# A change to a kernel

A Trainium2 kernel in raw Bass. Each change is traced through the code before it is run; then its result is given, and at the end why.

## The inputs

From the reference program:

~~~python
D_MODEL = 1024
BATCH = 1
SEQ = 512
DEPTH = 1
DEC_BATCH = 8
DEC_SEQ = 4
PAST_LEN = 4096
PAGE_SIZE = 128
HEAD_DIM = 64
Q_BLOCK = 128
NSA_HEADS = 8
NSA_KV_GROUPS = 2
NSA_HPG = NSA_HEADS // NSA_KV_GROUPS
CMP_LEN = 32
CMP_STRIDE = 16
CMP_HIDDEN = 2 * HEAD_DIM
SLC_LEN = 64
SLC_TOPN = 16
SLC_Q_BLOCK = 64
NSA_WIN = 512
FORCE_BONUS = 1.0e4
RWKV_HEADS = 8
RWKV_W = RWKV_HEADS * HEAD_DIM
R_DECAY = 64
R_ICLR = 64
R_GATE = 128
SHIFT_W = 3 * RWKV_W + R_DECAY + R_ICLR + R_GATE
GN_EPS = 64e-5
DIL_CONFIGS = ((128, 1), (512, 4), (2048, 16))
DIL_HPG = 4
DIL_HEADS = DIL_HPG * len(DIL_CONFIGS)
DIL_W = DIL_HEADS * HEAD_DIM
FF_HIDDEN = -(-8 * D_MODEL // (3 * 256)) * 256
NSA_Q = NSA_HEADS * HEAD_DIM
NSA_KV = 2 * NSA_KV_GROUPS * HEAD_DIM
NSA_GATE = 3 * NSA_HEADS
IN_SPLITS = (NSA_Q, NSA_KV, NSA_KV, NSA_KV, NSA_GATE, SHIFT_W, DIL_W, DIL_W, DIL_W, 3 * D_MODEL)
IN_W = sum(IN_SPLITS)
DEEPNORM_ALPHA = (2 * DEPTH) ** 0.25
DEEPNORM_BETA = (8 * DEPTH) ** -0.25
~~~

The reference program's inputs, by name, type and shape:

~~~text
x_prompt: float32 [1, 512, 1024]
x_sample: float32 [8, 4, 1024]
cache_nsa_cmp: float32 [1, 320, 2, 2, 128, 64]
cache_nsa_slc: float32 [1, 320, 2, 2, 128, 64]
cache_nsa_win: float32 [1, 8, 2, 2, 512, 64]
state_rwkv: float32 [1, 8, 8, 64, 64]
state_rwkv_shift: float32 [1, 8, 1, 1792]
cache_dil0: float32 [1, 8, 2, 4, 128, 64]
cache_dil1: float32 [1, 8, 2, 4, 512, 64]
cache_dil2: float32 [1, 8, 2, 4, 2048, 64]
page_table: int32 [8, 32]
c_prompt: float32 [1, 1024]
c_sample: float32 [8, 1024]
w_ada: float32 [1, 1024, 6144]
b_ada: float32 [1, 6144]
w_in: float32 [1, 1024, 8472]
phi_w1: float32 [1, 2, 32, 64, 128]
phi_pe: float32 [1, 2, 32, 64]
phi_w2: float32 [1, 2, 128, 64]
rw_mu: float32 [1, 1792]
rw_w0: float32 [1, 512]
rw_w2: float32 [1, 64, 512]
rw_a0: float32 [1, 512]
rw_a2: float32 [1, 64, 512]
rw_g2: float32 [1, 128, 512]
rw_kk: float32 [1, 512]
rw_ka: float32 [1, 512]
rw_rk: float32 [1, 8, 64]
rw_gn_g: float32 [1, 512]
rw_gn_b: float32 [1, 512]
w_br_a: float32 [1, 512, 1024]
w_br_b: float32 [1, 512, 1024]
w_br_c: float32 [1, 256, 1024]
w_o: float32 [1, 1024, 1024]
ln1_g: float32 [1, 1024]
ln1_b: float32 [1, 1024]
ln2_g: float32 [1, 1024]
ln2_b: float32 [1, 1024]
w_ffn1: float32 [1, 1024, 5632]
w_ffn2: float32 [1, 2816, 1024]
~~~

## The kernel

This version passes the check below. Parts that the changes do not touch are left out, as marked.

~~~python
import math
from contextlib import ExitStack
import numpy as np
import concourse.bass as bass
from concourse import mybir
P = 128
D = 1024
KD = D // P
SEQ = 512
DB, DT = 8, 4
NS = DB * DT
NT = SEQ + NS
HN = NT // 2
HD = 64
# ... lines 15 to 20 left out
FF = 2816
# ... lines 22 to 26 left out
NC_P = (SEQ - 32) // 16 + 1
NC_S = (PAST + DT - 32) // 16 + 1
# ... lines 29 to 66 left out
        self.eng, self.sem, self.n = eng, sem, 0
# ... lines 68 to 88 left out
        sem, sb, ps = (f(nc, ctx, "ada") for f in (sem_maker, sb_maker, ps_maker))
# ... lines 90 to 98 left out
        loaded = sem("loaded")
# ... lines 100 to 126 left out
            def _(act):
                act.wait_ge(loaded, NLOAD)
                nc.scalar.activation(c9[:, :], c9[:, :], ACT.Silu).then_inc(silu, 1)
# ... lines 130 to 187 left out
def split_high(eng, hi, x):
    return eng.tensor_copy(hi, x)
def split_low(eng, lo, x, hi):
    return eng.tensor_tensor(lo, x, hi.bitcast(F32), ALU.subtract)
# ... lines 192 to 197 left out
def in_projection(nc, a, m):
# ... lines 199 to 201 left out
    with ExitStack() as ctx:
        sem, sb, ps = (f(nc, ctx, "inp") for f in (sem_maker, sb_maker, ps_maker))
# ... lines 204 to 209 left out
        hsplit, wsplit, ch, done, evac, stored = sem("hsplit"), sem("wsplit"), sem("ch"), sem("done"), sem("evac"), [sem(f"st{i}") for i in range(4)]
        last = {g: n for n, (g, *_) in enumerate(tiles)}
        w_r = a["w_in"][0].rearrange("(k p) n -> p k n", p=P)
        with nc.Block() as block:
            @block.sync
            def _(sp):
                for g, (c, n, _) in enumerate(groups):
                    if g >= NW:
                        sp.wait_ge(wsplit, last[g - NW] + 1)
                    sp.dma_start(w[:, g % NW, :, 0:n], w_r[:, :, c:c + n]).then_inc(wl[g % NW], 16)
            @block.tensor
            def _(pe):
                for n, (g, j, t, rows) in enumerate(tiles):
                    pe.wait_ge(wsplit, n + 1)
                    if n >= 4:
                        pe.wait_ge(evac, n - 3)
                    for k in range(KD):
                        if n == 0:
                            pe.wait_ge(hsplit, k + 1)
                        i = split_product(pe, acc[0:rows, n % 4], (wh[:, n % 3, k, 0:rows], wl_[:, n % 3, k, 0:rows]),
                                          (hh[:, k], hl[:, k]), k == 0, k == KD - 1)
                    i.then_inc(done, 1)
            @block.vector
            def _(dve):
                c = Chain(dve, ch)
                for k in range(KD):
                    c(split_high(dve, hh[:, k], m["hT"][:, k]))
                    split_low(dve, hl[:, k], m["hT"][:, k], hh[:, k]).then_inc(hsplit, 1)
                for n, (g, j, t, rows) in enumerate(tiles):
                    if j == 0:
                        dve.wait_ge(wl[g % NW], 16 * (g // NW + 1))
                    if n >= 3:
                        dve.wait_ge(done, n - 2)
                    x = w[:, g % NW, :, j * P:j * P + rows]
                    c(split_high(dve, wh[:, n % 3, :, 0:rows], x))
                    split_low(dve, wl_[:, n % 3, :, 0:rows], x, wh[:, n % 3, :, 0:rows]).then_inc(wsplit, 1)
            @block.scalar
            def _(act):
                for n, (g, j, t, rows) in enumerate(tiles):
                    act.wait_ge(done, n + 1)
                    if n >= 4:
                        act.wait_ge(stored[n % 4], 16 * (n // 4))
                    nc.scalar.activation(halves(o[0:rows, n % 4, :]), acc[0:rows, n % 4, :, 0:HN], ACT.Copy).then_inc(evac, 1)
                    act.wait_ge(evac, n + 1)
                    act.dma_start(a["PT"][t * P:t * P + rows, :], o[0:rows, n % 4, :]).then_inc(stored[n % 4], 16)
                for s in range(4):
                    act.wait_ge(stored[s], 16 * len(range(s, len(tiles), 4)))
def token_major(nc, a, m):
    fgroups = [(i, min(4, len(TM_TILES) - i)) for i in range(0, len(TM_TILES), 4)]
    work = [(t, i, n) for t in range(5) for i, n in fgroups]
    with ExitStack() as ctx:
        sem, sb, ps = (f(nc, ctx, "tok") for f in (sem_maker, sb_maker, ps_maker))
# ... lines 262 to 269 left out
        loaded, turned, kept, pturned, pkept, sig = (
            sem(s) for s in ("loaded", "turned", "kept", "pturned", "pkept", "sig"))
        out = m["shift_rows_out"]
        rows = lambda t: P if t < 4 else NS
        with nc.Block() as block:
            @block.sync
            def _(sp):
                for i, t in enumerate(TM_TILES):
                    sp.dma_start(ft[:, i, :], a["PT"][t * P:(t + 1) * P, :]).then_inc(loaded, 16)
                t = TILE0["pb"] * P
                sp.dma_start(pt[:, :, :], a["PT"][t:t + SHIFT_W, SEQ - 1:NT].rearrange("(n p) t -> p n t", p=P)).then_inc(loaded, 16)
                t = TILE0["ga"] * P
                sp.dma_start(gt[:, :], a["PT"][t:t + 24, :]).then_inc(loaded, 16)
# ... lines 283 to 301 left out
            def _(dve):
                dve.wait_ge(pturned, 1)
                dve.tensor_copy(gate[:, 0:4, :], pp[:, 0, 0:P].rearrange("p (t c) -> p t c", t=4)[:, :, 0:24])
                dve.tensor_copy(gate[0:NS, 4, :], pp[0:NS, 0, P:P + 24]).then_inc(pkept, 1)
                for g in range(4):
                    n = min(512, SHIFT_W - g * 512)
                    dve.wait_ge(pturned, g + 2)
                    dve.tensor_copy(pbs[:, g * 512:g * 512 + n], pp[0:NS + 1, (g + 1) % 4, 0:n]).then_inc(pkept, 1)
                for w, (t, i0, n) in enumerate(work):
                    dve.wait_ge(turned, w + 1)
                    dve.tensor_copy(tok[0:rows(t), t, i0 * P:(i0 + n) * P], tp[0:rows(t), w % 4, 0:n * P]).then_inc(kept, 1)
            @block.scalar
            def _(act):
# ... lines 315 to 327 left out
                for t in range(5):
                    act.dma_start(a["TM"][t * P:t * P + rows(t), :], tok[0:rows(t), t, :]).then_inc(out, 16)
                n_out += 5
                act.wait_ge(out, 16 * n_out)
def new_cache_rows(sp, a, out):
    n = 0
    TM = a["TM"]
# ... lines 335 to 338 left out
    for g, (win, _) in enumerate(DIL):
# ... lines 340 to 344 left out
    for b in range(DB):
        rows = TM[SEQ + b * DT:SEQ + (b + 1) * DT]
        for name, col in (("cmp", 0), ("slc", 256), ("win", 512)):
            o = a[f"o_{name}_s"][0, b]
            w = o.shape[2]
            sp.dma_start(o.rearrange("v g t d -> t (v g) d")[w - DT:w],
                         rows[:, col:col + 256].rearrange("t (c d) -> t c d", d=HD)).then_inc(out, 16)
            n += 1
        for g, (win, _) in enumerate(DIL):
            for v in range(2):
                col = TM_COL["kc" if v == 0 else "vc"] + g * 256
                sp.dma_start(a[f"o_dil{g}_s"][0, b, v].rearrange("h t d -> t h d")[win - DT:win],
                             rows[:, col:col + 256].rearrange("t (c d) -> t c d", d=HD)).then_inc(out, 16)
# ... lines 358 to 360 left out
def shift_caches(sp, a, copied):
    n = 0
    for name, w, heads, cut in (("win", 512, 4, 4), ("dil0", 128, 8, 1), ("dil1", 512, 8, 4), ("dil2", 2048, 8, 28)):
        src = a["cache_nsa_win" if name == "win" else f"cache_{name}"][0].rearrange("b v h t d -> (b v h) (t d)")
        dst = a[f"o_{name}_s"][0].rearrange("b v h t d -> (b v h) (t d)")
        src, dst = src[:, DT * HD:], dst[:, 0:(w - DT) * HD]
        sp.dma_start(dst.rearrange("r (c n) -> r c n", c=cut), src.rearrange("r (c n) -> r c n", c=cut)).then_inc(copied, 16)
# ... lines 368 to 380 left out
        sem, sb, ps = (f(nc, ctx, "rw") for f in (sem_maker, sb_maker, ps_maker))
# ... lines 382 to 392 left out
def rwkv_elementwise(nc, a, m, pb, xm, cum, masks, gam, kk, kp, bb, r, k, v, gate, bonus):
    prm = m["prm"]
    with ExitStack() as ctx:
        sem, sb, ps = (f(nc, ctx, "rwe") for f in (sem_maker, sb_maker, ps_maker))
# ... lines 397 to 406 left out
        loaded, sht, ch, ach, z_in, z, zout, sqr, kkn, kkn2, bin_, bsum, exps, dqt, dqc, stored, cums, cumd, vdone, xmd = (sem(s) for s in (
            "loaded", "sht", "ch", "ach", "z_in", "z", "zout", "sqr", "kkn", "kkn2", "bin", "bsum", "exps", "dqt", "dqc", "stored", "cums", "cumd", "vdone", "xmd"))
        with nc.Block() as block:
            @block.sync
            def _(sp):
                t = TILE0["pb"] * P
                sp.dma_start(pb[:, :, :], a["PT"][t:t + SHIFT_W, :].rearrange("(n p) t -> p n t", p=P)).then_inc(loaded, 16)
                sp.dma_start(shs[:, :], a["state_rwkv_shift"][0].rearrange("b o w -> (b o) w")).then_inc(loaded, 16)
                sp.dma_start(w2[0:64, :], a["rw_w2"][0]).then_inc(loaded, 16)
                sp.dma_start(w2[64:128, :], a["rw_a2"][0]).then_inc(loaded, 16)
                sp.dma_start(g2[:, :], a["rw_g2"][0]).then_inc(loaded, 16)
                sp.dma_start(masks[:, :, :], a["c_masks"].rearrange("l p q -> p l q")).then_inc(loaded, 16)
                sp.wait_ge(dqc, 6)
                sp.dma_start(a["DQ"], dq[:, :, :]).then_inc(stored, 16)
                sp.wait_ge(stored, 16)
# ... lines 422 to 452 left out
            def _(act):
# ... lines 454 to 456 left out
                for n in range(12):
                    which, t = n // 4, n % 4
                    act.wait_ge(z, n + 1)
                    src = acc[:, n % 4, :, 0:HN]
# ... lines 461 to 528 left out
class SampleRecurrence:
    HR = HD // 2
    HH = HR // 2
    def __init__(self, nc, a, m, pb, xm, sem, sb):
        self.a, self.out = a, m["sample_state_out"]
        flat = lambda x: x.rearrange("p n t -> p (n t)")
        self.S = flat(m["oaT"][:, :, :])[:, 0:self.HR * HD].rearrange("p (i j) -> p i j", j=HD)
# ... lines 536 to 543 left out
        self.loaded, self.ch, self.done, self.back = (sem(s) for s in ("sloaded", "sch", "sdone", "sback"))
        self.n_loads = 0
    def load(self, sp):
        st, HR = self.a["state_rwkv"][0].rearrange("b h i j -> (b h) i j"), self.HR
        for ih in range(2):
            sp.dma_start(self.S[ih * 64:ih * 64 + 64], st[:, ih * HR:(ih + 1) * HR, :]).then_inc(self.loaded, 16)
            for b in range(DB):
                p0 = ih * 64 + b * 8
                rows = self.a["DQ"][b * DT:(b + 1) * DT]
                for t in range(DT):
                    sp.dma_start(self.q[t][p0:p0 + 8], rows[t, 0:5].rearrange("q (h d) -> h q d", h=8)).then_inc(self.loaded, 16)
                sp.dma_start(self.vs[p0:p0 + 8], rows[:, 5, :].rearrange("t (h d) -> h t d", h=8)[:, :, ih * HR:(ih + 1) * HR]).then_inc(self.loaded, 16)
        self.n_loads = 2 + 2 * DB * (DT + 1)
    def step(self, pool, c, t):
# ... lines 558 to 576 left out
        if t == DT - 1:
            pool.sem_inc(self.done, 1)
# ... lines 579 to 595 left out
def rwkv_chunks(nc, a, m, pb, xm, kk, kp, bb, r, k, v, cum, masks, gam):
    NL = 6
    STRICT, INCL, LOW0 = 6, 7, 8
    with ExitStack() as ctx:
        sem, sb, ps = (f(nc, ctx, "rwc") for f in (sem_maker, sb_maker, ps_maker))
# ... lines 601 to 610 left out
        S = sb("S", [P, 4, HD])
# ... lines 612 to 621 left out
        ch, turned, tkept, prod, pkept, lvx, xk, lvy, lvk, masked, x1, x1k, u, uk, od, ok, sd, sk, fin, fink, s0, akd, akk, osp, oadd = (
            sem(s) for s in ("ch", "turned", "tkept", "prod", "pkept", "lvx", "xk", "lvy", "lvk", "masked", "x1", "x1k",
# ... lines 624 to 626 left out
        at = lambda h: (slice((h % 2) * 64, (h % 2) * 64 + 64), h // 2)
# ... lines 628 to 630 left out
        with nc.Block() as block:
            @block.sync
            def _(sp):
                sample.load(sp)
                new_cache_rows(sp, a, m["token_rows_out"])
                shift_caches(sp, a, m["copied"])
                sample.store(sp)
            @block.tensor
            def _(pe):
                for n, src in enumerate((bb, kp, v)):
                    for t in range(4):
                        w = n * 4 + t
                        if w >= 4:
                            pe.wait_ge(tkept, w - 3)
# ... lines 645 to 648 left out
                pe.wait_ge(tkept, 12)
# ... lines 650 to 728 left out
            def _(pool):
                c = Chain(pool, sample.ch)
                pool.memset(S[:, :, :], 0.0).then_inc(s0, 1)
                for t in range(DT):
                    sample.step(pool, c, t)
            @block.vector
            def _(dve):
                c_ = Chain(dve, ch)
                for n, dst in enumerate((bt, kt, vt)):
                    for t in range(4):
                        w = n * 4 + t
                        dve.wait_ge(turned, w + 1)
                        dve.tensor_copy(dst[:, t, :], pp[:, w % 4 // 2, w % 2]).then_inc(tkept, 1)
                mask = lambda n: masks[:, n:n + 1, :].to_broadcast([P, 8, P])
                eye = m["ident"][:, :].unsqueeze(1).to_broadcast([P, 8, P])
                for t in range(5):
# ... lines 745 to 778 left out
                    for c in (2 * s, 2 * s + 1):
                        cb = slice((c % 2) * 64, (c % 2) * 64 + 64)
# ... lines 781 to 799 left out
            def _(act):
                for c in range(NCH):
                    act.wait_ge(osp, c + 1)
                    nc.scalar.activation(m["obT"][:, :, c * CH:(c + 1) * CH], pOs.rearrange("p (f c) -> p f c", f=4), ACT.Copy).then_inc(ok, 1)
                act.wait_ge(fink, 1)
                act.dma_start(a["o_rwkv_p"][0, 0].rearrange("h i j -> i h j"), so[:, :, :]).then_inc(out, 16)
                act.wait_ge(out, 16)
def rwkv_norm(nc, a, m, gate, bonus):
    o, prm = m["obT"], m["prm"]
    with ExitStack() as ctx:
        sem, sb, ps = (f(nc, ctx, "rwn") for f in (sem_maker, sb_maker, ps_maker))
# ... lines 811 to 813 left out
        ch, mean, cen, var, std = (sem(s) for s in ("ch", "mean", "cen", "var", "std"))
        with nc.Block() as block:
            @block.tensor
            def _(pe):
                for t in range(4):
                    head_sums(pe, acc[:, t], m["headones"][:, :], o[:, t]).then_inc(mean, 1)
                for t in range(4):
                    pe.wait_ge(cen, t + 1)
                    head_sums(pe, acc[:, t], m["headones"][:, :], sq[:, t]).then_inc(var, 1)
            @block.scalar
            def _(act):
                for t in range(4):
                    act.wait_ge(var, t + 1)
                    nc.scalar.activation(halves(sq[:, t]), acc[:, t, :, 0:HN], ACT.Sqrt, bias=eps[:, :], scale=1.0 / HD).then_inc(std, 1)
            @block.vector
            def _(dve):
                c = Chain(dve, ch)
# ... lines 831 to 843 left out
def debug(nc, a, m, name, n):
    if "dbg" in a:
        sem = nc.alloc_semaphore("dbgs" + name)
        with nc.Block() as block:
            @block.sync
            def _(sp):
                dbg = bass.AP(tensor=a["dbg"].tensor, offset=0, ap=[[n, P], [1, n]])
                v = m[name][:, :, :] if len(m[name].shape) == 3 else m[name][:, :, :, :].rearrange("p a b c -> p (a b) c")
                sp.dma_start(dbg, v.rearrange("p a b -> p (a b)")[:, 0:n]).then_inc(sem, 16)
                sp.wait_ge(sem, 16)
def compress(nc, a, m):
# ... lines 855 to 857 left out
    rows = lambda s: P if s < DB else SEQ // 16
    nwin = lambda s: NC_S if s < DB else NC_P
    tmark, n = [], 0
    for s, c in work:
        tmark.append(n)
# ... lines 863 to 881 stand in the diff
        with nc.Block() as block:
            @block.sync
# ... lines 884 to 895 stand in the diff
                pool.wait_ge(idx, 5)
                src = a["cache_nsa_cmp"][0].rearrange("n v g (c l) d -> (n v g c) (l d)", l=16)
# ... lines 898 to 907 stand in the diff
            def _(pe):
                pe.wait_ge(loaded, 80)
                pe.transpose(pK[:, 0, 0:32], per[:, :], m["ident"][0:32, 0:32]).then_inc(pet, 1)
                pe.wait_ge(pek, 1)
                for v in range(2):
                    for c in range(16):
                        i = pe.matmul(pH[:, 0, v:v + 1], w1[:, v, c, :], peT[:, v * 16 + c:v * 16 + c + 1], start=(c == 0), stop=(c == 15))
                i.then_inc(hcd, 1)
                pe.wait_ge(hck, 1)
                def turn(w):
# ... lines 918 to 923 left out
                    k = tmark[w]
                    for h in range(nhalf(s)):
                        for kq in range(2):
                            if k >= 4:
# ... lines 928 to 934 stand in the diff
                def hidden(w):
                    s, c = work[w]
# ... lines 937 to 946 stand in the diff
                    v, g = c // 2, c % 2
                    pe.wait_ge(act_, w + 1)
                    if w >= 2:
                        pe.wait_ge(ok, w - 1)
                    nw = nwin(s)
                    if v == 0:
                        i = pe.matmul(pK[g * HD:(g + 1) * HD, w % 2, 0:nw], w2[:, 0, :], hid[:, w % 2, 0:nw], start=True, stop=True)
                    else:
                        for h in range(nhalf(s)):
                            n = min(P, nw - h * P)
# ... lines 957 to 967 left out
            def _(act):
                act.wait_ge(hck, 1)
                for w, (s, c) in enumerate(work):
                    act.wait_ge(hd, w + 1)
                    if w >= 2:
                        act.wait_ge(od, w - 1)
                    nc.scalar.activation(hid[:, w % 2, 0:nwin(s)], pH[:, w % 2, 0:nwin(s)], ACT.Gelu_apprx_tanh,
                                         bias=hc[:, c // 2:c // 2 + 1]).then_inc(act_, 1)
            @block.vector
            def _(dve):
                ch = Chain(dve, ix)
                dve.wait_ge(loaded, 80)
                ch(dve.tensor_scalar(pt[:, :], pt[:, :], 32.0, None, ALU.mult))
                ch(dve.tensor_tensor(pt[:, :], pt[:, :], lane[:, 0:1].to_broadcast([P, 2 * DB]), ALU.add))
                for c in range(4):
                    dve.tensor_scalar(m["idx"][:, c, :], pt[:, :], float(8 * c), None, ALU.add).then_inc(idx, 1)
                dve.wait_ge(idx, 4)
# ... lines 985 to 992 stand in the diff
                        dve.wait_ge(hd, w - 1)
                    k = tmark[w]
# ... lines 995 to 1002 stand in the diff
                    v, g = c // 2, c % 2
                    dve.wait_ge(od, w + 1)
                    nw = nwin(s)
                    if v == 0:
                        gp = slice(g * HD, (g + 1) * HD)
                        dve.tensor_copy(m["kcT"][gp, s, 0:nw], pK[gp, w % 2, 0:nw]).then_inc(ok, 1)
                    else:
                        for h in range(nhalf(s)):
                            n = min(P, nw - h * P)
# ... lines 1012 to 1020 left out
def layer_norm_t(nc, a, m, tag, xin, out_tokens=None, gain="ln1"):
    prm = m["prm"]
    with ExitStack() as ctx:
        sem, sb, ps = (f(nc, ctx, tag) for f in (sem_maker, sb_maker, ps_maker))
# ... lines 1025 to 1030 left out
        pT = ps("pT", [P, 2, 512])
        ch, o1, summed, cen, var, std, ready, turned, kept = (sem(s) for s in (
            "ch", "o1", "summed", "cen", "var", "std", "ready", "turned", "kept"))
        stored = [m["y_out0"], m["y_out1"]]
        work = [(t, h) for t in range(5) for h in range(2)] if out_tokens else []
        rows = lambda t: P if t < 4 else NS
        with nc.Block() as block:
            @block.tensor
            def _(pe):
# ... lines 1040 to 1049 left out
                for w, (t, h) in enumerate(work):
# ... lines 1051 to 1054 left out
                    for j in range(4):
                        i = pe.transpose(pT[0:rows(t), w % 2, j * P:(j + 1) * P], xin[:, 4 * h + j, t * P:t * P + rows(t)], m["ident"][:, :])
                    i.then_inc(turned, 1)
            @block.scalar
            def _(act):
                act.wait_ge(var, KD)
                nc.scalar.activation(halves(sq[:, 0]), acc[:, 1, :, 0:HN], ACT.Sqrt, bias=eps[:, :], scale=1.0 / D).then_inc(std, 1)
                if work:
                    for w, (t, h) in enumerate(work):
                        act.wait_ge(kept, w + 1)
                        if t < 4:
                            dst = a[out_tokens[0]][0, t * P:(t + 1) * P, h * 512:(h + 1) * 512]
                        else:
                            dst = a[out_tokens[1]].rearrange("b t d -> (b t) d")[:, h * 512:(h + 1) * 512]
                        act.dma_start(dst, y[0:rows(t), w % 2, :]).then_inc(stored[w % 2], 16)
                    for s in range(2):
                        act.wait_ge(stored[s], 16 * (len(work) // 2))
            @block.vector
            def _(dve):
                c = Chain(dve, ch)
# ... lines 1075 to 1089 left out
                for w, (t, h) in enumerate(work):
# ... lines 1091 to 1093 left out
                    dve.tensor_copy(y[0:rows(t), w % 2, :], pT[0:rows(t), w % 2, :]).then_inc(kept, 1)
# ... lines 1095 to 1102 left out
def merge(nc, a, m):
    BR = (("w_br_a", "oaT", 4), ("w_br_b", "obT", 4), ("w_br_c", "ocT", 2))
    with ExitStack() as ctx:
        sem, sb, ps = (f(nc, ctx, "mrg") for f in (sem_maker, sb_maker, ps_maker))
# ... lines 1107 to 1113 left out
        loaded, wol, sig, done, used, ch, out, oused = (sem(s) for s in ("loaded", "wol", "sig", "done", "used", "ch", "out", "oused"))
        gl = [sem(f"g{i}") for i in range(2)]
        with nc.Block() as block:
            @block.sync
            def _(sp):
                at = 0
                for name, _, n in BR:
                    sp.dma_start(wb[:, at:at + n, :], a[name][0].rearrange("(k p) n -> p k n", p=P)).then_inc(loaded, 16)
# ... lines 1122 to 1131 left out
            def _(act):
                for n in range(KD):
                    act.wait_ge(gl[n % 2], 48 * (n // 2 + 1))
                    nc.scalar.activation(gt[:, 3 * (n % 2):3 * (n % 2) + 3, :], gt[:, 3 * (n % 2):3 * (n % 2) + 3, :], ACT.Sigmoid).then_inc(sig, 1)
            @block.tensor
            def _(pe):
                pe.wait_ge(loaded, 48)
                for n in range(KD):
                    at = 0
# ... lines 1141 to 1161 left out
            def _(dve):
                c = Chain(dve, ch)
                for n in range(KD):
# ... lines 1165 to 1170 left out
                    dve.sem_inc(used, 1)
                    dve.wait_ge(done, w + 2)
                    c(dve.tensor_tensor(halves(t2[:, :]), ac(w + 1), g(1), ALU.mult))
                    dve.sem_inc(used, 1)
# ... lines 1175 to 1179 left out
                for n in range(KD):
                    dve.wait_ge(out, n + 1)
                    gated_residual(dve, c, m["xT"], n, acc[:, n % 4, :, 0:HN], m["modT"], 2 * KD, t1[:, :])
                    dve.sem_inc(oused, 1)
    layer_norm_t(nc, a, m, "ln1", m["xT"])
def feed_forward(nc, a, m):
# ... lines 1186 to 1190 left out
    with ExitStack() as ctx:
        sem, sb, ps = (f(nc, ctx, "ffn") for f in (sem_maker, sb_maker, ps_maker))
# ... lines 1193 to 1199 left out
        loaded = [sem(f"w{i}") for i in range(3)]
        hsplit, wsplit, done, sd, used, used2, ch = (sem(s) for s in ("hsplit", "wsplit", "done", "sd", "used", "used2", "ch"))
        w1r = a["w_ffn1"][0].rearrange("(k p) n -> p k n", p=P)
        w2r = a["w_ffn2"][0].rearrange("(k p) n -> p k n", p=P)
        with nc.Block() as block:
            @block.sync
            def _(sp):
                for i, (t, u, k0, nk) in enumerate(PIECES):
                    if i >= 3:
                        sp.wait_ge(wsplit, i - 2)
                    src = w2r[:, k0:k0 + nk, t * P:(t + 1) * P] if u == 2 else w1r[:, :, u * FF + t * P:u * FF + (t + 1) * P]
                    sp.dma_start(w[:, i % 3, 0:nk, :], src).then_inc(loaded[i % 3], 16)
# ... lines 1212 to 1231 left out
            def _(act):
                for t in range(NF):
                    act.wait_ge(done, 2 * t + 1)
                    if t >= 2:
                        act.wait_ge(used, t - 1)
                    nc.scalar.activation(halves(sil[:, t % 2]), acc[:, 2 * t % 4, :, 0:HN], ACT.Silu).then_inc(sd, 1)
            @block.vector
            def _(dve):
                c = Chain(dve, ch)
                for k in range(KD):
# ... lines 1242 to 1250 left out
                    dve.sem_inc(hsplit, 1)
                def split(i):
# ... lines 1253 to 1257 left out
                    split_low(dve, wl[:, i % 3, 0:nk], w[:, i % 3, 0:nk], wh[:, i % 3, 0:nk]).then_inc(wsplit, 1)
                split(0)
                split(1)
                for t in range(NF):
# ... lines 1262 to 1269 left out
                    dve.sem_inc(used, 1)
                for n in range(-1, KD):
# ... lines 1272 to 1277 left out
                    dve.sem_inc(used2, 1)
    layer_norm_t(nc, a, m, "ln2", m["xT"], out_tokens=("o_y_p", "o_y_s"), gain="ln2")
def prompt_attention(nc, a, m):
# ... lines 1281 to 1284 left out
    with ExitStack() as ctx:
        sem, sb, ps = (f(nc, ctx, "pat") for f in (sem_maker, sb_maker, ps_maker))
# ... lines 1287 to 1295 left out
        pT = sb("pT", [P, 2, 3, SEQ])
# ... lines 1297 to 1301 left out
        loaded, qs, sc, sx, ex, wt, sd, tr, tk, pv, oe, ch = (
            sem(n) for n in ("loaded", "qs", "sc", "sx", "ex", "wt", "sd", "tr", "tk", "pv", "oe", "ch"))
# ... lines 1304 to 1320 left out
        with nc.Block() as block:
# ... lines 1322 to 1382 left out
            def _(act):
# ... lines 1384 to 1386 left out
                for i in range(NU + 2):
                    if i < NU:
# ... lines 1389 to 1396 left out
                        else:
                            act.wait_ge(ex, 4 * i + 3)
                            act.sem_inc(ex, 1)
                    if i >= 2:
# ... lines 1401 to 1403 left out
                        for b in range(3):
# ... lines 1405 to 1408 left out
                            nc.scalar.activation(pT[0:r, u % 2, b, 0:c], pX[0:r, b, 0:c], ACT.Copy).then_inc(tk, 1)
            @block.gpsimd
            def _(pool):
                for u in range(NU):
                    pool.wait_ge(wt, u + 1)
                    for b in range(3):
                        n = branch(u, b)[3]
                        pool.tensor_scalar(s[:, u % 3, b, 0:n], s[:, u % 3, b, 0:n], st[:, u % 4, 2, b:b + 1], None, ALU.mult).then_inc(sd, 1)
# ... lines 1417 to 1459 left out
        sb = sb_maker(nc, ctx, "sna")
# ... lines 1461 to 1469 left out
def sample_compressed(nc, a, m):
    QD, gd, osum, selb = m["QD"], m["gd"], m["osum"], m["selb"]
    with ExitStack() as ctx:
        sem, sb, ps = (f(nc, ctx, "sco") for f in (sem_maker, sb_maker, ps_maker))
# ... lines 1474 to 1481 left out
        pT = sb("pT", [P, 2, 2, P])
# ... lines 1483 to 1490 left out
        loaded, qz, qdd, sc, sx, ex, pn, tr, tk, im, ik, gs, od, ch = (sem(n) for n in (
            "loaded", "qz", "qdd", "sc", "sx", "ex", "pn", "tr", "tk", "im", "ik", "gs", "od", "ch"))
        with nc.Block() as block:
# ... lines 1494 to 1516 left out
            def _(pool):
                pool.memset(QD[:, :, :], 0.0).then_inc(qz, 1)
# ... lines 1519 to 1548 left out
            def _(act):
                for g in range(2):
                    act.wait_ge(sx, g + 1)
                    nc.scalar.activation(s[:, g, :], s[:, g, :], ACT.Exp, bias=st[:, g, 0:1], accum_out=st[:, g, 1:2]).then_inc(ex, 1)
            @block.vector
            def _(dve):
# ... lines 1555 to 1569 left out
                for g in range(2):
# ... lines 1571 to 1573 left out
                    dve.tensor_copy(pT[0:n, g, 1, :], pX[0:n, g, P:2 * P]).then_inc(tk, 1)
# ... lines 1575 to 1592 left out
def sample_window(nc, a, m):
    QD, gd, osum = m["QD"], m["gd"], m["osum"]
    W = 512
    with ExitStack() as ctx:
        sem, sb, ps = (f(nc, ctx, "swi") for f in (sem_maker, sb_maker, ps_maker))
# ... lines 1598 to 1601 left out
        KT = sb("KT", [P, 2, 512])
        s = sb("s", [P, 2, W + DT])
        bias = sb("bias", [P, W + DT])
        pT = sb("pT", [P, 2, 5, P])
# ... lines 1606 to 1611 left out
        loaded, kt, kk, sc, scn, sx, ex, tr, tk, od, ch, ok = (sem(n) for n in (
            "loaded", "kt", "kk", "sc", "scn", "sx", "ex", "tr", "tk", "od", "ch", "ok"))
        with nc.Block() as block:
            @block.sync
            def _(sp):
                for b in range(DB):
                    for v, buf in ((0, K), (1, V)):
                        for g in range(GRP):
                            sp.dma_start(buf[:, b, :, g * HD:(g + 1) * HD], a["cache_nsa_win"][0, b, v, g].rearrange("(p l) d -> p l d", l=4)).then_inc(loaded, 16)
                t = TILE0["kvw"] * P
                sp.dma_start(KN[:, :], a["PT"][t:t + P, SEQ:NT]).then_inc(loaded, 16)
                c = TM_COL["win"] + P
                sp.dma_start(VN[:, :, :], a["TM"][SEQ:NT, c:c + P].rearrange("(b q) c -> q b c", q=DT)).then_inc(loaded, 16)
                sp.dma_start(bias[:, :], a["c_wbias"]).then_inc(loaded, 16)
            NLOAD = 16 * (4 * DB + 3)
            @block.tensor
            def _(pe):
# ... lines 1629 to 1646 left out
                for g in range(2):
# ... lines 1648 to 1657 left out
                    for b in range(4):
                        o = pO[32 * b:32 * b + 32, 0:P]
                        rows = slice(32 * b, 32 * b + 32)
# ... lines 1661 to 1665 left out
            def _(act):
                for g in range(2):
                    act.wait_ge(sx, DB + g + 1)
                    nc.scalar.activation(s[:, g, :], s[:, g, :], ACT.Exp, bias=st[:, g, 0:1], accum_out=st[:, g, 1:2]).then_inc(ex, 1)
            @block.vector
            def _(dve):
# ... lines 1672 to 1690 left out
                for g in range(2):
                    dve.wait_ge(tr, g + 1)
                    dve.tensor_copy(pT[:, g, 0:4, :], pX[:, 0, :].rearrange("p (l r) -> p l r", l=4)).then_inc(tk, 1)
                    dve.tensor_copy(pT[0:DT, g, 4, :], pX[0:DT, 1, 0:P]).then_inc(tk, 1)
# ... lines 1695 to 1698 left out
                    dve.sem_inc(ok, 1)
def sample_selected(nc, a, m):
    QD, gd, osum, selb, idx = m["QD"], m["gd"], m["osum"], m["selb"], m["idx"]
    NKS = 2
    with ExitStack() as ctx:
        sem, sb, ps = (f(nc, ctx, "ssl") for f in (sem_maker, sb_maker, ps_maker))
# ... lines 1705 to 1709 left out
        KT = sb("KT", [P, 2, 512])
# ... lines 1711 to 1713 left out
        pT = KT
# ... lines 1715 to 1721 left out
        loaded, kt, kk, sc, sx, scn, snk, mx, ex, tr, tk, od, ok, ch, ft, kr = (sem(n) for n in (
# ... lines 1723 to 1726 left out
        with nc.Block() as block:
            @block.sync
            def _(sp):
                t = TILE0["kvs"] * P
                sp.dma_start(KN[:, :], a["PT"][t:t + P, SEQ:NT]).then_inc(loaded, 16)
                c = TM_COL["slc"] + P
                sp.dma_start(VN[:, :, :], a["TM"][SEQ:NT, c:c + P].rearrange("(b q) c -> q b c", q=DT)).then_inc(loaded, 16)
                sp.dma_start(rel, a["c_rel"].partition_broadcast(P)).then_inc(loaded, 16)
                sp.dma_start(nbias[:, :], a["c_nbias"]).then_inc(loaded, 16)
            @block.gpsimd
            def _(pool):
                src = a["cache_nsa_slc"][0].rearrange("n v g (c l) d -> (n v g c) (l d)", l=16)
# ... lines 1739 to 1754 left out
            def _(pe):
# ... lines 1756 to 1774 left out
                for g in range(2):
# ... lines 1776 to 1798 left out
                    def values(t):
                        k = 40 * g + 32 + t
                        pe.wait_ge(kk, k + 1)
                        for b in range(4):
                            for j in range(4):
                                n = 4 * t + j
                                h, l = n // 16, n % 16
                                i = pe.matmul(pO[32 * b:32 * b + 32, 0:P], pT[:, k % 2, j * P + 32 * b:j * P + 32 * b + 32],
# ... lines 1807 to 1822 left out
            def _(act):
                for g in range(2):
                    for u in range(8 * g, 8 * g + 8):
                        act.wait_ge(kg[u % NKS], 32 * (u // NKS + 1))
                        if u >= 2:
                            act.wait_ge(kt, 4 * (u - 1))
                        nc.scalar.activation(KR[:, u % 2].rearrange("p l (g d) -> p g l d", g=GRP),
                                             K[:, u % NKS].rearrange("p g (l d) -> p g l d", l=16), ACT.Copy).then_inc(kr, 1)
                    act.wait_ge(mx, g + 1)
                    nc.scalar.activation(s[:, :], s[:, :], ACT.Exp, bias=st[:, g, 0:1], accum_out=st[:, g, 1:2]).then_inc(ex, 1)
            @block.vector
            def _(dve):
                c = Chain(dve, ch)
# ... lines 1836 to 1839 left out
                def score(w):
                    b = w // 8
                    r = slice(32 * (b % 4), 32 * (b % 4) + 32)
# ... lines 1843 to 1847 left out
                for g in range(2):
                    for w in range(32 * g, 32 * g + 32):
                        dve.wait_ge(kt, w + 1)
                        k = w + 8 * g
                        def free():
                            if w - 32 * g >= 2:
                                dve.wait_ge(sc, w - 1)
                            elif g:
# ... lines 1856 to 1886 left out
                for f in range(2):
                    for g in range(GRP):
                        for n in range(HPG):
                            r = slice((n % 2) * HD, (n % 2) * HD + HD)
# ... lines 1891 to 1897 stand in the diff
    loads = [("w_in", c, t) for c, _, t in GROUPS if t >= TILE0["gm"]]
    loads += [("w_ada", t * P, t) for t in range(2 * KD, MODT, 4)]
    n_gate = sum(l[0] == "w_in" for l in loads)
    with ExitStack() as ctx:
        sem, sb, ps = (f(nc, ctx, "sdi") for f in (sem_maker, sb_maker, ps_maker))
        kv = [sb(f"kv{i}", [P, NK, HD]) for i in range(3)]
# ... lines 1904 to 1909 left out
        tot = sb("tot", [P, 2])
        o = sb("o", [P, 3, HD])
        oo = sb("oo", [P, HD])
        pq = ps("pq", [P, 2, 512])
# ... lines 1914 to 1920 stand in the diff
        acc = ps("acc", [P, 2, 2, 512])
        wl = [sem(f"w{i}") for i in range(NW)]
# ... lines 1923 to 1930 stand in the diff
            new = a["TM"][SEQ:NT, c:c + 256].rearrange("(b i) (h d) -> h b i d", i=DT, h=4)
            for h in range(4):
                if g > 0:
                    own = a["TM"][SEQ:NT, c + h * HD:c + (h + 1) * HD]
                    sp.dma_start(buf[NS * h:NS * (h + 1), NK - 1, :], own).then_inc(done, 16)
                for t in range(DT):
# ... lines 1937 to 1940 left out
                    else:
                        src = cache[:, v, h].rearrange("b (i r) d -> b r i d", r=dil)[:, t]
                        sp.dma_start(dst[:, 0:NK - 1, :], src).then_inc(done, 16)
        with nc.Block() as block:
            @block.sync
            def _(sp):
                t = TILE0["qc"] * P
                sp.dma_start(qf[:, :, :], a["PT"][t:t + 768, SEQ:NT].rearrange("(n p) t -> p n t", p=P)).then_inc(fl, 16)
                sp.dma_start(bias[:, :, :], a["c_dbias"]).then_inc(loaded, 16)
                rows(sp, 0, 0, kv[0], kvl[0])
                sp.wait_ge(qk, 2)
                sp.dma_start(a["QC"], qt[:, :]).then_inc(qst, 16)
                sp.wait_ge(qst, 16)
# ... lines 1954 to 1963 stand in the diff
                    src, col, _ = loads[l]
                    act.dma_start(w[:, l % NW, :, :], a[src][0].rearrange("(k p) n -> p k n", p=P)[:, :, col:col + 512]).then_inc(wl[l % NW], 16)
                def softmax(g):
                    act.wait_ge(sx, g + 1)
# ... lines 1968 to 1970 left out
                at = SOFTMAX_AFTER
                for l, (src, _, t0) in enumerate(loads):
                    for j in range(4):
                        if src == "w_in":
# ... lines 1975 to 1982 left out
                        if (l, j) in at:
                            softmax(at.index((l, j)))
                    if src == "w_ada":
# ... lines 1986 to 1995 left out
            def _(pe):
# ... lines 1997 to 2000 left out
                for l, (src, _, _) in enumerate(loads):
                    pe.wait_ge(wl[l % NW], 16 * (l // NW + 1))
                    for j in range(4):
                        if src == "w_in":
# ... lines 2005 to 2007 left out
                            for k in range(KD):
                                for h in range(2):
                                    i = pe.matmul(acc[:, n % 2, h, 0:HN], w[:, l % NW, k, j * P:(j + 1) * P],
                                                  m["hT"][:, k, h * HN:(h + 1) * HN], start=(k == 0), stop=(k == KD - 1))
                            i.then_inc(gdone, 1)
                        else:
# ... lines 2014 to 2016 left out
                            elif j == 0:
# ... lines 2018 to 2021 left out
                    if src == "w_ada":
# ... lines 2023 to 2026 left out
            def _(dve):
                c = Chain(dve, ch)
                dve.wait_ge(qtr, 1)
                dve.tensor_scalar(qt[:, 0:512], pq[0:NS, 0, :], HD ** -0.5, None, ALU.mult).then_inc(qk, 1)
                dve.tensor_scalar(qt[:, 512:768], pq[0:NS, 1, 0:256], HD ** -0.5, None, ALU.mult).then_inc(qk, 1)
# ... lines 2032 to 2045 stand in the diff
                    dve.sem_inc(kvused, 1)
                dve.tensor_reduce(tot[:, 0:1], st[:, 0, :], AX, ALU.min).then_inc(sx, 1)
                dve.wait_ge(ex, 4)
# ... lines 2049 to 2056 left out
                for h in range(4):
                    r = slice((h % 2) * HD, (h % 2) * HD + HD)
# ... lines 2059 to 2064 left out
def build(nc, a):
    with ExitStack() as ctx:
        def sb(name, shape, dt=F32):
            return ctx.enter_context(nc.sbuf_tensor(name, shape, dt))
# ... lines 2069 to 2076 left out
        with ExitStack() as mixer:
            for name, chunks in (("hT", KD), ("oaT", 4), ("obT", 4), ("ocT", 2)):
# ... lines 2079 to 2095 left out
        def _(sp):
            sp.wait_ge(m["copied"], 16 * 4)
# ... lines 2098 to 2101 left out
def constants():
# ... lines 2103 to 2133 left out
    c["dbias"] = np.stack([-np.array(slopes(12))[4 * g + h][:, None] * d * (128 - np.arange(129))
                           for g, (_, d) in enumerate(DIL)], 1).astype(np.float32)
    return c
_INS = ["x_prompt", "x_sample", "cache_nsa_cmp", "cache_nsa_slc", "cache_nsa_win", "state_rwkv",
        "state_rwkv_shift", "cache_dil0", "cache_dil1", "cache_dil2", "page_table", "c_prompt", "c_sample",
        "w_ada", "b_ada", "w_in", "phi_w1", "phi_pe", "phi_w2", "rw_mu", "rw_w0", "rw_w2", "rw_a0", "rw_a2",
# ... lines 2140 to 2170 left out
~~~

## The check

Each version is built for the chip and then run in the instruction-level simulator with its race detector on. The run must end, and the outputs must be finite and agree with the reference within bounds. A version can fail by a data race, a semaphore race, a deadlock, NaN or inf, wrong values, a read of memory that it has not written, or a refusal by the build. The simulator fills memory that was never written with NaN and refuses most reads of bytes that still belong to an earlier tile.

## Change 1, to the kernel above

~~~diff
--- before.py
+++ after.py
@@ -863,19 +863,23 @@
         n += 2 * nhalf(s)
     with ExitStack() as ctx:
         sem, sb, ps = (f(nc, ctx, "cmp") for f in (sem_maker, sb_maker, ps_maker))
-        w1 = sb("w1", [P, 2, 16, P])
+        w1h, w1l = sb("w1h", [P, 2, 16, P], F32R), sb("w1l", [P, 2, 16, P], F32R)
         w2 = sb("w2", [P, 2, HD])
         per = sb("per", [32, P])
         peT = sb("peT", [P, 32])
         hc = sb("hc", [P, 2])
-        R = sb("R", [P, 2, 2, 4, 1024])
-        RT = sb("RT", [P, 2, 8, 256])
+        R = [[sb("R0", [P, 4, 1024]), sb("R1", [P, 4, 1024])],
+             [sb("R2", [P, 4, 1024]), m["hT"][:, :, :].rearrange("p k t -> p (k t)")[:, 0:4096].rearrange("p (c n) -> p c n", c=4)]]
+        RTh, RTl = sb("RTh", [P, 2, 8, 257], F32R), sb("RTl", [P, 2, 8, 257], F32R)
+        zero = sb("zero", [P, 16])
+        w1 = R[1][0][:, :, :].rearrange("p c n -> p (c n)").rearrange("p (v c h) -> p v c h", v=2, c=16)
         hid = sb("hid", [P, 2, 256])
         pt = sb("pt", [P, 2 * DB], I32)
         lane = sb("lane", [P, 1], I32)
         pT = ps("pT", [P, 4, 512])
         pH = ps("pH", [P, 2, 512])
         pK = ps("pK", [P, 2, 512])
+        wfree = sem("wfree")
         loaded, idx, ix, pet, pek, hcd, hck, turned, tkept, hd, act_, od, ok = (
             sem(s) for s in ("loaded", "idx", "ix", "pet", "pek", "hcd", "hck", "turned", "tkept", "hd", "act", "od", "ok"))
         got, got_p = [sem(f"got{i}") for i in range(2)], sem("gotp")
@@ -884,12 +888,12 @@
             def _(sp):
                 sp.dma_start(pt[:, :], a["page_lanes"]).then_inc(loaded, 16)
                 sp.dma_start(lane[:, :], a["c_lane"]).then_inc(loaded, 16)
-                sp.dma_start(w1[:, :, :, :], a["phi_w1"][0].rearrange("v l d h -> v (l d) h").rearrange("v (c p) h -> p v c h", p=P)).then_inc(loaded, 16)
+                sp.dma_start(w1, a["phi_w1"][0].rearrange("v l d h -> v (l d) h").rearrange("v (c p) h -> p v c h", p=P)).then_inc(loaded, 16)
                 sp.dma_start(w2[:, :, :], a["phi_w2"][0].rearrange("v h d -> h v d")).then_inc(loaded, 16)
                 sp.dma_start(per[:, :], a["phi_pe"][0].rearrange("v l d -> (v l d)").rearrange("(c p) -> c p", p=P)).then_inc(loaded, 16)
                 sp.wait_ge(tkept, tmark[4 * (DB - 1)])
                 sp.wait_ge(m["token_rows_out"], 16 * NEW_ROW_STORES)
-                sp.dma_start(R[0:32, DB % 2, 0, :, :],
+                sp.dma_start(R[DB % 2][0][0:32, :, :],
                              a["o_cmp_p"][0, 0].rearrange("v g (c l) d -> c (v g) (l d)", l=16)).then_inc(got_p, 16)
             @block.gpsimd
             def _(pool):
@@ -898,10 +902,12 @@
                 for s in range(DB):
                     if s >= 2:
                         pool.wait_ge(tkept, tmark[4 * (s - 1)])
+                    elif s == 1:
+                        pool.wait_ge(wfree, 3)
                     for h in range(2):
                         for c in range(4):
                             pool.indirect_dma_start(
-                                out=R[:, s % 2, h, c, :], out_offset=None, in_=src,
+                                out=R[s % 2][h][:, c, :], out_offset=None, in_=src,
                                 in_offset=bass.IndirectOffsetOnAxis(ap=m["idx"][:, c, 2 * s + h:2 * s + h + 1], axis=0),
                             ).then_inc(got[s % 2], 16)
             @block.tensor
@@ -928,7 +934,7 @@
                                 pe.wait_ge(tkept, k - 3)
                             for j in range(4):
                                 kc = kq * 4 + j
-                                i = pe.transpose(pT[:, k % 4, j * P:j * P + rows(s)], R[0:rows(s), s % 2, h, c, kc * P:(kc + 1) * P],
+                                i = pe.transpose(pT[:, k % 4, j * P:j * P + rows(s)], R[s % 2][h][0:rows(s), c, kc * P:(kc + 1) * P],
                                                  m["ident"][0:rows(s), 0:rows(s)])
                             i.then_inc(turned, 1)
                             k += 1
@@ -937,10 +943,15 @@
                     pe.wait_ge(tkept, tmark[w] + 2 * nhalf(s))
                     if w >= 2:
                         pe.wait_ge(act_, w - 1)
-                    nw = nwin(s)
+                    nw = nwin(s) + 1
+                    if w == 0:
+                        pe.wait_ge(wfree, 3)
                     for q in range(16):
-                        i = pe.matmul(pH[:, w % 2, 0:nw], w1[:, c // 2, q, :], RT[:, w % 2, q % 8, q // 8:q // 8 + nw],
-                                      start=(q == 0), stop=(q == 15))
+                        lo, hi = w1l[:, c // 2, q, :], w1h[:, c // 2, q, :]
+                        x = slice(q // 8, q // 8 + nw)
+                        xh, xl = RTh[:, w % 2, q % 8, x], RTl[:, w % 2, q % 8, x]
+                        for n, (l, r) in enumerate(((hi, xh), (hi, xl), (lo, xh))):
+                            i = pe.matmul(pH[:, w % 2, 0:nw], l, r, start=(q == 0 and n == 0), stop=(q == 15 and n == 2))
                     i.then_inc(hd, 1)
                 def project(w):
                     s, c = work[w]
@@ -985,8 +996,16 @@
                 dve.sem_inc(idx, 1)
                 dve.wait_ge(pet, 1)
                 dve.tensor_copy(peT[:, :], pK[:, 0, 0:32]).then_inc(pek, 1)
+                ch(split_high(dve, w1h[:, :, :, :], w1))
+                split_low(dve, w1l[:, :, :, :], w1, w1h[:, :, :, :]).then_inc(wfree, 1)
+                ch(dve.memset(zero[:, :], 0.0))
+                for x in (RTh, RTl):
+                    ch(dve.tensor_copy(x[:, :, :, 256], zero[:, :].rearrange("p (s k) -> p s k", s=2)))
+                dve.sem_inc(wfree, 1)
                 dve.wait_ge(hcd, 1)
                 dve.tensor_copy(hc[:, :], pH[:, 0, 0:2]).then_inc(hck, 1)
+                dve.wait_ge(hck, 1)
+                dve.sem_inc(wfree, 1)
                 def keep(w):
                     s, c = work[w]
                     if w >= 2:
@@ -995,8 +1014,10 @@
                     for h in range(nhalf(s)):
                         for kq in range(2):
                             dve.wait_ge(turned, k + 1)
-                            dve.tensor_copy(RT[:, w % 2, kq * 4:kq * 4 + 4, h * P:h * P + rows(s)],
-                                            pT[:, k % 4, :].rearrange("p (j c) -> p j c", j=4)[:, :, 0:rows(s)]).then_inc(tkept, 1)
+                            at = (slice(None), w % 2, slice(kq * 4, kq * 4 + 4), slice(h * P, h * P + rows(s)))
+                            x = pT[:, k % 4, :].rearrange("p (j c) -> p j c", j=4)[:, :, 0:rows(s)]
+                            ch(split_high(dve, RTh[at], x))
+                            split_low(dve, RTl[at], x, RTh[at]).then_inc(tkept, 1)
                             k += 1
                 def result(w):
                     s, c = work[w]
@@ -1891,7 +1912,7 @@
                             src = pF[g * HD:(g + 1) * HD, f, 0:P].rearrange("p (b g q n) -> p g n b q", b=4, g=2, q=DT)[:, g, n]
                             dst = m["oaT"][r, 2 * g + n // 2, SEQ + 16 * f:SEQ + 16 * f + 16].rearrange("p (b q) -> p b q", q=DT)
                             dve.tensor_copy(dst, src)
-SOFTMAX_AFTER = [(1, 1), (3, 1), (5, 3)]
+SOFTMAX_AFTER = [(1, 3), (3, 3), (7, 3)]
 def sample_dilated(nc, a, m):
     NK = 129
     NW = 2
@@ -1914,7 +1935,7 @@
         pf = ps("pf", [P, 512])
         fl, qtr, qk, qst, loaded, sx, ex, ch, fin, ft = (sem(n) for n in (
             "fl", "qtr", "qk", "qst", "loaded", "sx", "ex", "ch", "fin", "ft"))
-        kvl = [sem(f"kvl{i}") for i in range(3)]
+        kvl = [sem(f"kvl{n}") for n in range(6)]
         kvused = sem("kvused")
         w = sb("w", [P, NW, KD, 512])
         go = sb("go", [P, 2, NT])
@@ -1923,8 +1944,6 @@
         gdone, gevac, mdone, mevac = (sem(n) for n in ("gdone", "gevac", "mdone", "mevac"))
         gst = [sem(f"gst{i}") for i in range(2)]
         NROW = [32, 20, 20]
-        def row_count(n):
-            return 16 * sum(NROW[i // 2] for i in range(n % 3, n + 1, 3))
         def rows(sp, g, v, buf, done):
             cache, (win, dil) = a[f"cache_dil{g}"][0], DIL[g]
             c = TM_COL["kc" if v == 0 else "vc"] + 256 * g
@@ -1954,10 +1973,16 @@
                 for h in range(4):
                     sp.dma_start(q[NS * h:NS * (h + 1), :, :],
                                  a["QC"].rearrange("q (g h d) -> q g h d", g=3, h=4)[:, :, h, :]).then_inc(loaded, 16)
-                for n in range(1, 6):
+                for n in (2, 4):
                     if n >= 3:
                         sp.wait_ge(kvused, n - 2)
-                    rows(sp, n // 2, n % 2, kv[n % 3], kvl[n % 3])
+                    rows(sp, n // 2, 0, kv[n % 3], kvl[n])
+            @block.gpsimd
+            def _(pool):
+                for n in (1, 3, 5):
+                    if n >= 3:
+                        pool.wait_ge(kvused, n - 2)
+                    rows(pool, n // 2, 1, kv[n % 3], kvl[n])
             @block.scalar
             def _(act):
                 def load(l):
@@ -2032,14 +2057,14 @@
                 dve.wait_ge(loaded, 16 * 5)
                 for g in range(3):
                     K, V = kv[2 * g % 3], kv[(2 * g + 1) % 3]
-                    dve.wait_ge(kvl[2 * g % 3], row_count(2 * g))
+                    dve.wait_ge(kvl[2 * g], 16 * NROW[g])
                     c(dve.tensor_tensor(K[:, :, :], K[:, :, :], q[:, g, :].unsqueeze(1).to_broadcast([P, NK, HD]), ALU.mult))
                     c(dve.tensor_reduce(s[:, g, :], K[:, :, :], AX, ALU.add))
                     dve.sem_inc(kvused, 1)
                     c(dve.tensor_tensor(s[:, g, :], s[:, g, :], bias[:, g, :], ALU.add))
                     dve.tensor_reduce(st[:, 0, g:g + 1], s[:, g, :], AX, ALU.max, negate=True).then_inc(sx, 1)
                     dve.wait_ge(ex, g + 1)
-                    dve.wait_ge(kvl[(2 * g + 1) % 3], row_count(2 * g + 1))
+                    dve.wait_ge(kvl[2 * g + 1], 16 * NROW[g])
                     t3 = V[:, :, :].rearrange("p n d -> p d n")
                     c(dve.tensor_tensor(t3, t3, s[:, g, :].unsqueeze(1).to_broadcast([P, HD, NK]), ALU.mult))
                     c(dve.tensor_reduce(o[:, g, :], t3, AX, ALU.add))
~~~

### Trace

1. Hunks in the diff's order.
- Compress allocation: `w1h`/`w1l` and `RTh`/`RTl` in F32R. `R` becomes three tensors plus a view of `m["hT"]`. `w1` becomes a view of `R[1][0]`. `zero` and `wfree` are new.
- Compress sync: `w1` load and prompt `R[DB % 2][0]` target.
- Compress gpsimd: wait on `wfree` at s == 1, new gather targets.
- Compress tensor: transposes read the list form of `R`. `hidden` does three F32R products per q, with `nw` one larger.
- Compress vector: weight split, pad column, `wfree` increments, split in `keep`.
- Dilated: `SOFTMAX_AFTER`, six `kvl`, odd row loads moved to gpsimd, waits of `16 * NROW[g]`.

2. Shapes of the views. `R[1][0]` holds 4 × 1024 = 4096 fp32 per partition, and `(v c h)` is 2 × 16 × 128 = 4096. `hT` holds 8 × 544 = 4352, of which 0:4096 is cut to 4 × 1024. Both keep the partition in dim 0 and stay inside their tensor row.

3. Space. Old: w1 16384, R 65536, RT 16384 = 98304 bytes per partition. New: 32768 + 49152 + 2 × 16448 + 64 = 114880. Growth is 16576 bytes. The resident buffers of `build` are left out, so no total can be formed. PSUM in compress is unchanged at 8 banks.

4. Can the s = 1 gather overwrite `w1` in R2 while it is still needed? Its readers are the `hc` matmuls on PE and the two DVE splits. Pool has `pool.wait_ge(wfree, 3)`. The increments are one on `split_low`, one `sem_inc` after the zero copies and one after `hck`. Reaching 3 requires all three, so the completion of `split_low` is included. `split_high` is chained. The third follows `dve.wait_ge(hcd, 1)`, which the last PE matmul on `w1` raises; matmuls complete in order. All readers are covered.

5. Do these increments make a semaphore race? All come from DVE, and both waits ask for the full total of 3. No subset can meet them.

6. Start-up cycle? PE waits `loaded` 80, transposes, and waits `pek`. DVE gives `pek` before its splits, then reaches `hcd`, which PE gives after `pek`. DVE gives `hck`, then the third `wfree`. PE passes `hck`, turns window 0, and `hidden(0)` needs `tkept`, which DVE gives after the prologue. Pool's s = 0 gathers need only `idx` 5. Nothing loops back.

7. Pad column. `NC_S` = 4068 // 16 + 1 = 255, so `nw` = 256. For q 0..7 columns 0:256 are read, for q 8..15 columns 1:257. `keep` writes 0:128 and 128:256, and column 256 comes from `zero`. The `zero` memset is chained before the copies, both arrays and both slots are covered, and PE waits `wfree` 3 at w == 0. For the prompt `NC_P` = 31 and `nw` = 32, so columns 1:33 are read while `keep` writes 0:32. Column 32 still holds split data of a sample window in that slot, written and finite. The extra output column 31 stays out of the activation, which reads `0:nwin(s)`. No unwritten byte is consumed.

8. The split in `keep`. `ch(split_high(...))` completes before `split_low` reads `RTh[at]`. `split_low` has one PSUM input and one SBUF input, legal for VectorE. `tkept` now rises on `split_low`, after both reads of `pT`, so PE's `k - 3` wait still protects the bank. Overwriting slot w % 2 is behind `dve.wait_ge(hd, w - 1)`, and `hd` is raised by the last product of q = 15.

9. Product flags. `start` is only at q = 0, n = 0 and `stop` only at q = 15, n = 2: 48 matmuls in one group over 256 fp32 columns, inside one bank. Terms are hi·xh, hi·xl, lo·xh, with the dropped lo·xl tiny. Both operands are F32R everywhere. `pH` bank 0 was used by `hc`; `hidden(0)` comes after `hck`, so DVE's read is finished. The Trainium skill does not say whether an fp32r moving operand may start at an odd element; it only requires element alignment, which 4-byte offsets meet.

10. Gather reuse. s = 2 writes `R[0]` after `tkept` reaches `tmark[4]`, when all s = 0 windows were transposed. s = 3 into R2 and `hT` waits `tmark[8]`, the end of s = 1. The prompt load waits `tmark[28]`, the end of s = 6, and writes `R[0][0]`. Correct for each trip.

11. Is `hT` dead when compress overwrites it? `sample_dilated` still reads `m["hT"][:, k, h * HN:(h + 1) * HN]` for the merge gates. If compress is called first, those gates come from cache bytes and the values are wrong. If `sample_dilated` is called first, nothing printed reads `hT` afterwards. The calls stand in left-out lines of `build`. Definition order does not settle it: `merge` is defined before `prompt_attention`, yet it consumes what attention writes. `sample_dilated` reads PT, TM, caches and `hT`, and nothing printed there comes from compress, so an early call is possible. This stays open.

12. Dilated loads. n = 0 and 2, 4 on SP: `kv[0]`, `kv[2]`, `kv[1]`. n = 1, 3, 5 on Pool: `kv[1]`, `kv[0]`, `kv[2]`. DVE's K and V are n = 2g and 2g + 1 with the same modulo. Reuse: n = 3 waits `kvused` 1 (K of g = 0 done), n = 4 waits 2 (V of g = 0), n = 5 waits 3 (K of g = 1). Each is the previous owner's release. Each `kvl[n]` belongs to one `rows` call, and the waits are 512, 320, 320: the full count of all its DMAs. For g > 0, 4 × (1 + 4) = 20 agrees. Different queues never share a semaphore.

13. Does Pool run ahead of data? `rows` reads caches, which are inputs, and TM, written in an earlier phase, while `QC` is a different DRAM tensor. Pool only does plain DMAs without transpose or PSUM.

14. `SOFTMAX_AFTER`. The 3 × 1024 gate columns are 24 tiles, so six loads if in groups of four; `w_ada` loads follow, so (7, 3) lands on an ada load if at least two exist. `j` runs 0..3 for each load. ACT waits `sx` g + 1; DVE for g = 2 needs only `kvl[4]`, `kvl[5]` and earlier `ex`. SP and Pool wait only on `kvused`. No ACT to DVE cycle appears in the printed lines; the ada evacuation lines are left out.

15. Weighing. Ordering, padding, counts and operand rules all close. The riskiest new access is the s = 1 gather into R2 and the `hT` view; its R2 half is closed by `pool.wait_ge(wfree, 3)` with the third increment after `hck`. The `hT` half rests on the unseen call order, with wrong values as the failure if compress precedes `sample_dilated`, and the unseen space total is a smaller risk. The forecast is a pass with that reservation.

Verdict before the run: it passes the check (chance of passing: 67 in 100).

### Result

The version passed the check.

## Why change 1 passed

A near version failed with a data race:

~~~text
RaceCondition: Single-core race (core 0)
WRITE(cmp_R2) without proper synchronization with prior op READ(cmp_R2) which is PE instruction #4269, but this WRITE is only synchronized with PE instructions through #4268. The current op is SDMA packets on SWDGE queue 0 (qPoolDynamic) engines 0,1,2,3,4,5,6,7,8,9,10,11,12,13,14,15 (#80 on engine 0).
Prior Instruction I-7273 :  PE Matmult wait:S[cmp_pek]>=1 out=[dt.float32@cmp_pH_set:[[1024, 128], [1, 1]]] in=[dt.float32@cmp_peT_set:[[32, 128], [1, 1]], dt.float32@cmp_R2_set:[[4096, 128], [1, 128]]] start_tensor_calc=True stop_tensor_calc=False tile_size=(128, 128) tile_position=(0, 0) 
[cut]
~~~

From that version to this one:

~~~diff
--- before.py
+++ after.py
@@ -904,5 +904,5 @@
                         pool.wait_ge(tkept, tmark[4 * (s - 1)])
                     elif s == 1:
-                        pool.wait_ge(wfree, 2)
+                        pool.wait_ge(wfree, 3)
                     for h in range(2):
                         for c in range(4):
~~~

The place most easily broken is the buffer that the weights now share with a gather target. `w1 = R[1][0]...` puts the weights in `cmp_R2`, and Pool's s = 1 gather writes `R[s % 2][h][:, c, :]` there. The readers are the two DVE splits and the PE matmuls for `pH[:, 0, v:v + 1]`.

DVE raises `wfree` three times: on `split_low`, after the zero copies, and after `hcd` and `hck`. PE raises `hcd` on its last such matmul, so only the third increment shows that PE has finished with `w1`. `pool.wait_ge(wfree, 3)` needs all three.

The near version waited for 2. Of PE's work, that value follows only the transpose, through `dve.wait_ge(pet, 1)`. The message fits: the write is ordered with PE "only ... through #4268", while the prior read is #4269, a matmul with `wait:S[cmp_pek]>=1` reading `cmp_R2_set`. By the printed code #4268 is likely the `pet` transpose.

The rule is in the code and the message: a semaphore value orders the overwrite only after readers whose completion it includes. The skill page on TensorE says matmuls complete in program order, so the one `hcd` covers all of them. A count of 3 cannot be met early, since `wfree` is raised only three times in all, so every one of them is needed.

The trace in hindsight. The forecast was right, and step 4 decided it by naming all three increments and the PE readers of `w1`. Step 14 has two false statements, neither of which alters the outcome. "SP and Pool wait only on `kvused`": SP also has `sp.wait_ge(qk, 2)` and `sp.wait_ge(qst, 16)`. DVE for g = 2 "needs only `kvl[4]`, `kvl[5]` and earlier `ex`": `dve.wait_ge(ex, g + 1)` needs `ex` 3, after it has raised its own `sx`.

The pass settles for the simulator the doubts of steps 3 and 11: the space fits, and the `hT` view costs no value that the check compares. Both rested on left-out lines of `build`. It also settles the odd start element of step 9 for the build and the simulator; the chip is not run.

To carry over. When a weight buffer becomes a view of a later gather's target, list every engine that reads the weights and check that the gather's wait value is reachable only after the last reader on each, here the `hc` matmuls as well as the DVE splits.
